# A change to a kernel

A Trainium2 kernel in raw Bass. Each change is traced through the code before it is run; then its result is given, and at the end why.

## The inputs

From the reference program:

~~~python
D_MODEL = 1024
BATCH = 1
SEQ = 256
DEPTH = 2
GRID_W = 64
CTX_LEN = 256
N_MOD = 6
EPS = 1e-6
N_EVEN = (DEPTH + 1) // 2
N_ODD = DEPTH // 2
MLA_HEADS = 8
MLA_NOPE = 64
MLA_ROPE = 32
MLA_V = 64
MLA_Q_RANK = 256
MLA_KV_RANK = 128
MLA_SCALE = (MLA_NOPE + MLA_ROPE) ** -0.5
CONV_CH = 512
CONV_WIDTH = 31
AB_IN = MLA_Q_RANK + MLA_KV_RANK + MLA_ROPE + 2 * CONV_CH
AB_MIX = MLA_HEADS * MLA_V + CONV_CH
ROPE_BASE = 10000.0
Q_BLOCK = 128
HG_HEADS = 8
HG_DK = 128
HG_DV = D_MODEL // HG_HEADS
HG_F = HG_HEADS * HG_DK
HG_V = HG_HEADS * HG_DV
HG_IN = 3 * HG_F + 2 * HG_V
HG_CHUNK = 64
PEER_HEADS = 8
PEER_NKEYS = 128
PEER_EXPERTS = PEER_NKEYS * PEER_NKEYS
PEER_QDIM = 256
PEER_HALF = PEER_QDIM // 2
PEER_TOPK = 16
PEER_BLOCK = 128
kernel_name = 'hybrid_mla_conformer_hgrn2_peer_block'
_drawn_inputs = setup_inputs
def setup_inputs(seed: int = 0) -> dict:
    key = jax.random.key(seed)
    ks = iter(jax.random.split(key, 32))
    def nrm(shape, scale):
        return jax.random.normal(next(ks), shape, jnp.float32) * scale
    def gain(shape):
        return 1.0 + nrm(shape, 0.02)
    d = D_MODEL
    return {
        'x': nrm((BATCH, SEQ, d), 1.0),
        'c': nrm((BATCH, d), 1.0),
        'ctx': nrm((BATCH, CTX_LEN, d), 1.0),
        'c_ctx': nrm((d,), 1.0),
        'ada_w': nrm((DEPTH, d, N_MOD * d), 0.5 * d ** -0.5),
        'ada_b': nrm((DEPTH, N_MOD * d), 0.02),
        'norm1_g': gain((DEPTH, d)),
        'norm2_g': gain((DEPTH, d)),
        'ab_w_in': nrm((N_EVEN, d, AB_IN), d ** -0.5),
        'mla_q_norm_g': gain((N_EVEN, MLA_Q_RANK)),
        'mla_w_uq': nrm((N_EVEN, MLA_Q_RANK, MLA_HEADS * (MLA_NOPE + MLA_ROPE)), MLA_Q_RANK ** -0.5),
        'mla_kv_norm_g': gain((N_EVEN, MLA_KV_RANK)),
        'mla_w_ukv': nrm((N_EVEN, MLA_KV_RANK, MLA_HEADS * (MLA_NOPE + MLA_V)), MLA_KV_RANK ** -0.5),
        'conv_w': nrm((N_EVEN, CONV_WIDTH, CONV_CH), CONV_WIDTH ** -0.5),
        'conv_b': nrm((N_EVEN, CONV_CH), 0.02),
        'conv_ln_g': gain((N_EVEN, CONV_CH)),
        'conv_ln_b': nrm((N_EVEN, CONV_CH), 0.02),
        'ab_w_out': nrm((N_EVEN, AB_MIX, d), AB_MIX ** -0.5),
        'hg_w_in': nrm((N_ODD, d, HG_IN), d ** -0.5),
        'hg_lower_bound': nrm((DEPTH, 2, HG_F), 0.1),
        'hg_norm_g': gain((N_ODD, HG_V)),
        'hg_w_out': nrm((N_ODD, HG_V, d), HG_V ** -0.5),
        'peer_w_q': nrm((DEPTH, d, PEER_HEADS * PEER_QDIM), d ** -0.5),
        'peer_sub_keys': nrm((DEPTH, PEER_HEADS, 2, PEER_NKEYS, PEER_HALF), PEER_HALF ** -0.5),
        'peer_u': nrm((DEPTH, PEER_EXPERTS, d), d ** -0.5),
        'peer_v': nrm((DEPTH, PEER_EXPERTS, d), 0.25),
        'final_norm_g': gain((d,)),
    }
def setup_inputs(seed=0):
    import zlib
    import numpy as np
    out = dict(_drawn_inputs(seed))
    spreads = {}
    factors = {'ctx': 3.041,
     'norm1_g': 5.707,
     'norm2_g': 6.083,
     'mla_q_norm_g': 8.0,
     'mla_kv_norm_g': 8.0,
     'conv_b': 8.0,
     'conv_ln_g': 8.0,
     'conv_ln_b': 8.0,
     'hg_lower_bound': 3.781,
     'hg_norm_g': 8.0,
     'final_norm_g': 2.8}
    for name, (base, spread) in spreads.items():
        noise = np.random.default_rng([zlib.crc32(name.encode()), seed]).standard_normal(out[name].shape)
        drawn = base * np.exp(spread * noise) if base else spread * noise
        out[name] = __import__('jax').numpy.asarray(drawn.astype(out[name].dtype))
    for name, factor in factors.items():
        out[name] = (out[name] * factor).astype(out[name].dtype)
    return out
~~~

## The kernel

This version passes the check below. Parts that the changes do not touch are left out, as marked.

~~~python
import concourse.bass as bass
from concourse import mybir
from contextlib import ExitStack
FP32 = mybir.dt.float32
U32 = mybir.dt.uint32
ALU = mybir.AluOpType
ACT = mybir.ActivationFunctionType
AX = mybir.AxisListType.X
P = 128
D = 1024
KT = D // P
T = 256
N2 = 2 * T
EPS = 1e-6
MOD_TILES = 6 * KT
HEADS = 8
NOPE, ROPE, VDIM = 64, 32, 64
QK = NOPE + ROPE
MLA_SCALE = QK ** -0.5
CONV_T = 4
TAPS = 31
HALO = TAPS // 2
CHUNK = 64
TOPK = 16
RING = 4
# ... lines 26 to 31 stand in the diff
        self.eng, self.sem, self.base, self.n = eng, sem, base, 0
    def __call__(self, ins):
        self.n += 1
        ins.then_inc(self.sem, 1)
        self.eng.wait_ge(self.sem, self.base + self.n)
def build(nc, t, out):
    with ExitStack() as whole:
        def sem(name):
            return whole.enter_context(nc.semaphore(name))
        def sb(name, shape, dt=FP32, ctx=whole):
            return ctx.enter_context(nc.sbuf_tensor(name, shape, dt))
        def ps(name, shape, ctx):
            return ctx.enter_context(nc.psum_tensor(name, shape, FP32))
        xT = sb("xT", [P, KT, N2])
        cst = sb("cst", [P, C_END])
        ones = sb("ones", [P, P])
        vecs = sb("vecs", [P, 128])
        modT = sb("modT", [P, 2, 6, KT, 2])
        gainT = sb("gainT", [P, 2, 2, KT, 2])
        wring = sb("wring", [P, RING, KT * P])
        ident = cst[:, C_ID:C_ID + P]
        V_N1, V_N2, V_FIN, V_QG, V_KVG, V_CB, V_LNG, V_LNB, V_HGN = 0, 16, 32, 40, 42, 43, 47, 51, 55
# ... lines 54 to 61 stand in the diff
            first[name] = g
            g += n
        def load_tile(sp, name, i, g):
            if g >= RING:
                sp.wait_ge(acc_ready, g - (RING - 1))
            sp.dma_start(wring[:, g % RING, :], t[name][i]).then_inc(w_loaded[g % RING], 16)
        def lin_ahead(sp, which):
            if which + 1 < len(lin):
                name, n = lin[which]
                for j in range(RING):
                    load_tile(sp, lin[which + 1][0], j, first[name] + n + j)
        def lin_loads(sp, which):
            name, n = lin[which]
            for i in range(RING, n):
                load_tile(sp, name, i, first[name] + i)
            lin_ahead(sp, which)
        def lin_matmuls(pe, which, psum, rhs, n_cols, after=None):
            name, n = lin[which]
            g0 = first[name]
            for i in range(n):
                j = i % RING
                pe.wait_ge(w_loaded[j], 16 * ((g0 + i) // RING + 1))
                pe.wait_ge(acc_free, g0 + i + 1)
                for k in range(KT):
                    last = nc.tensor.matmul(psum[:, j, 0:n_cols], wring[:, j, k * P:(k + 1) * P],
                                            rhs(k), start=(k == 0), stop=(k == KT - 1))
                last.then_inc(acc_ready, 1)
                if after:
                    after(i)
        def lin_evac(eng, which, one):
            name, n = lin[which]
            g0 = first[name]
            for i in range(n):
                eng.wait_ge(acc_ready, g0 + i + 1)
                one(i, i % RING).then_inc(acc_free, 1)
        def lin_done(eng, which, tiles=None):
            name, n = lin[which]
            eng.wait_ge(acc_free, RING + first[name] + (tiles or n))
        s_xT, s_const, s_cond, s_sc, s_mod = sem("s_xT"), sem("s_const"), sem("s_cond"), sem("s_sc"), sem("s_mod")
        a_loaded = [sem(f"a_loaded{j}") for j in range(RING)]
        a_ready, a_copied, a_turned = sem("a_ready"), sem("a_copied"), sem("a_turned")
        GROUPS = 6 * D // 512
        FIRST = RING
        assert FIRST * 512 == 2 * D
        cond = ExitStack()
        scT = sb("scT", [P, KT, 2], ctx=cond)
        adab = sb("adab", [P, 2, MOD_TILES], ctx=cond)
        def mod_finish(chain, l, parts, columns):
            n0, n = parts[0] * KT, len(parts) * KT
            chain(nc.vector.tensor_tensor(modT[:, l].rearrange("p m k c -> p (m k) c")[:, n0:n0 + n], columns,
                                          adab[:, l, n0:n0 + n].unsqueeze(2).broadcast_to([P, n, 2]), ALU.add))
            for w in range(2):
                if 3 * w + 1 in parts:
                    gain = vecs[:, (V_N1, V_N2)[w] + 8 * l:][:, 0:8].unsqueeze(2).broadcast_to([P, KT, 2])
                    chain(nc.vector.scalar_tensor_tensor(
                        out=gainT[:, l, w], in0=modT[:, l, 3 * w + 1], scalar=1.0, in1=gain,
                        op0=ALU.add, op1=ALU.mult))
        def first_modulation(aw):
            with ExitStack() as c:
                rows = sb("rows", [P, FIRST, 512], ctx=c)
                pm = ps("pm", [P, FIRST, 512], c)
                pt = ps("pt", [P, 4 * FIRST, 2], c)
                block = c.enter_context(nc.Block())
                @block.sync
                def _(sp):
                    sp.dma_start(scT[:], t["cT"]).then_inc(s_cond, 16)
                    sp.dma_start(aw[:, 0, :], t["ada_w"][0]).then_inc(a_loaded[0], 16)
                    sp.dma_start(cst[:], t["consts"]).then_inc(s_const, 16)
                    sp.dma_start(vecs[:, 0:63], t["vecs"]).then_inc(s_const, 16)
                    sp.dma_start(adab[:].rearrange("p l n -> p (l n)"), t["ada_b"]).then_inc(s_const, 16)
                    for j in range(1, FIRST):
                        sp.dma_start(aw[:, j, :], t["ada_w"][j]).then_inc(a_loaded[j], 16)
                    sp.dma_start(xT[:], t["xT"]).then_inc(s_xT, 16)
                    for j in range(RING):
                        load_tile(sp, lin[0][0], j, j)
                    for j in range(FIRST):
                        sp.wait_ge(a_ready, j + 1)
                        sp.dma_start(aw[:, j, :], t["ada_w"][FIRST + j]).then_inc(a_loaded[j], 16)
                    sp.wait_ge(s_xT, 16)
                @block.gpsimd
# ... lines 142 to 144 left out
                def _(act):
                    act.wait_ge(s_cond, 16)
                    nc.scalar.activation(scT[:], scT[:], ACT.Silu).then_inc(s_sc, 1)
                @block.tensor
                def _(pe):
# ... lines 150 to 155 left out
                    pe.wait_ge(s_sc, 1)
# ... lines 157 to 168 left out
                def _(dve):
                    chain = Chain(dve, s_mod)
                    chain(nc.vector.memset(rows[:], 0.0))
                    dve.sem_inc(acc_free, RING)
# ... lines 173 to 179 left out
        sq_ready, sum_ready, rs_ready, y_ready, root_ready = (sem(f"norm_{x}") for x in ("sq", "sum", "rs", "y", "root"))
        def norm_phase(tag, src, dst, cols, l, w, c0=0, scratch=None):
            n = norms["done"]
            norms["done"] += 1
            with ExitStack() as c:
                if scratch is None:
                    sq = sb(f"{tag}_sqb", [P, KT, cols], ctx=c)
                    rs = sb(f"{tag}_rsb", [P, cols], ctx=c)
# ... lines 188 to 191 left out
                def affine(eng, k):
                    for c2 in range(cols // T):
# ... lines 194 to 207 left out
                def _(act):
                    for k in range(KT):
                        nc.scalar.activation(sq[:, k], src[:, k, c0:c0 + cols], ACT.Square).then_inc(sq_ready, 1)
# ... lines 211 to 216 left out
                def _(pe):
                    for k in range(KT):
                        pe.wait_ge(sq_ready, KT * n + k + 1)
                        last = nc.tensor.matmul(pn[:, 0:cols], ones[:], sq[:, k], start=(k == 0), stop=(k == KT - 1))
                    last.then_inc(sum_ready, 1)
                @block.vector
                def _(dve):
                    dve.wait_ge(sum_ready, n + 1)
                    nc.vector.tensor_scalar(rs[:], pn[:, 0:cols], 1.0 / D, EPS, ALU.mult, ALU.add).then_inc(rs_ready, 1)
# ... lines 226 to 228 left out
                    for k in range(KT):
                        nc.vector.tensor_tensor(dst[:, k, 0:cols], src[:, k, c0:c0 + cols], rs[:], ALU.mult).then_inc(y_ready, 1)
# ... lines 231 to 235 left out
        def residual_evac(psum, cols, l, part):
            def one(i, j):
                for c2 in range(cols // T):
# ... lines 239 to 245 left out
        with ExitStack() as c0:
            mix = sb("mix", [P, KT, N2], ctx=c0)
            with ExitStack() as c1:
                cT = sb("cT", [P, 12, N2], ctx=c1)
                with ExitStack() as c:
                    hT = sb("hT0", [P, KT, N2], ctx=c)
                    aw = sb("aw", [P, RING, KT * 512], ctx=c)
                    first_modulation(aw)
                    norm_phase("n0", xT, hT, N2, 0, 0)
                    part = sb("mod_part", [P, RING, 2, 512], ctx=c)
                    pl = ps("pl0", [P, RING, 512], c)
                    pc = ps("pc0", [P, 4 * (GROUPS - FIRST), 2], c)
                    m_part, m_used, m_turned, m_fin = (sem(f"mod0_{x}") for x in ("part", "used", "turned", "fin"))
                    m_loaded = [sem(f"mod0_loaded{j}") for j in range(RING)]
# ... lines 260 to 265 left out
                    def _(pool):
                        for n, g in enumerate(later):
                            if n >= RING:
                                pool.wait_ge(m_used, n - RING + 1)
                                pool.dma_start(aw[:, n % RING, :], t["ada_w"][g]).then_inc(m_loaded[n % RING], 16)
                    @block.vector
                    def _(dve):
                        for n in range(len(later)):
                            if n < RING:
                                dve.wait_ge(a_loaded[n], 32)
                            else:
                                dve.wait_ge(m_loaded[n % RING], 16)
                            if n >= RING:
                                dve.wait_ge(m_turned, n - RING + 1)
                            for k in range(KT):
                                for x in range(2):
                                    w, to = aw[:, n % RING, k * 512:(k + 1) * 512], part[:, n % RING, x, :]
# ... lines 283 to 290 left out
                            dve.sem_inc(m_used, 1)
# ... lines 292 to 294 left out
                    def _(pe):
                        def turn(i):
                            n = i - 3
                            if 0 <= n < len(later):
                                pe.wait_ge(m_used, n + 1)
                                for q in range(4):
                                    for x in range(2):
                                        last = nc.tensor.matmul(pc[:, 4 * n + q, x:x + 1],
                                                                part[:, n % RING, x, q * P:(q + 1) * P],
                                                                ones[:, 0:1], start=True, stop=True)
                                last.then_inc(m_turned, 1)
                        lin_matmuls(pe, 0, pl, lambda k: hT[:, k, :], N2, after=turn)
                    @block.scalar
                    def _(act):
                        lin_evac(act, 0, lambda i, j: nc.scalar.copy(cT[:, i:i + 1, :], pl[:, j:j + 1, :]))
                mla_phase(nc, t, sem, sb, ps, cT, mix, cst, vecs, ones, ident,
                          (V_QG, V_KVG, V_CB, V_LNG, V_LNB), scT, mod_finish)
            with ExitStack() as c:
                pl = ps("pl1", [P, RING, 512], c)
# ... lines 314 to 324 left out
        uv_loaded = [sem(f"uv_loaded{j}") for j in range(SLOTS)]
        def peer_layer(l):
            which = {0: 2, 1: 6}[l]
            peer_phase(nc, t, sem, sb, ps, xT, modT, cst, ident, l, norm_phase, load_tile, lin_ahead, which,
                       first[lin[which][0]], w_loaded, wring, acc_ready, acc_free, uv_loaded)
        peer_layer(0)
        hgrn_phase(nc, t, sem, sb, ps, xT, modT, cst, vecs, ones, ident, norm_phase, lin_loads,
                   lin_matmuls, lin_evac, lin_done, residual_evac, V_HGN)
        peer_layer(1)
        s_out = sem("s_out")
# ... lines 335 to 342 left out
def mla_phase(nc, t, sem, sb, ps, cT, mix, cst, vecs, ones, ident, cols, scT, mod_finish):
    V_QG, V_KVG, V_CB, V_LNG, V_LNB = cols
    rope_rows = slice(NOPE, QK)
    with ExitStack() as c:
# ... lines 347 to 354 left out
        m1_loaded = [sem(f"m1_loaded{j}") for j in range(2)]
        m1_ready, m1_copied, m1_turned, m1_done = (sem(f"m1_{x}") for x in ("ready", "copied", "turned", "done"))
        s_w = sem("mla_w")
        s_act, s_pe, s_dve, s_pool = sem("mla_act"), sem("mla_pe"), sem("mla_dve"), sem("mla_pool")
        s_q, s_qe, s_k, s_ke, s_v = (sem(f"mla_{x}") for x in ("q", "qe", "k", "ke", "v"))
        with ExitStack() as c2:
# ... lines 361 to 369 left out
            pq = ps("mla_pq", [P, 3, 512], c2)
# ... lines 371 to 385 left out
            def _(act):
                nc.scalar.activation(lat[:], cT[:, 0:3, :], ACT.Square).then_inc(s_act, 1)
                nc.scalar.copy(KS[rope_rows, 0:T], cT[QK:P, 3, 0:T]).then_inc(s_act, 1)
                act.wait_ge(s_dve, 2)
                nc.scalar.activation(rs[:], rs[:], ACT.Sqrt).then_inc(s_act, 1)
                for h in range(HEADS):
                    act.wait_ge(s_q, h + 1)
                    nc.scalar.copy(Q[:, h, :], pq[0:QK, h % 3, :])
                    nc.scalar.copy(QS[rope_rows, h, :], pq[QK:P, h % 3, 0:T]).then_inc(s_qe, 1)
                for m in range(4):
                    act.wait_ge(s_v, m + 1)
                    nc.scalar.copy(V[:, m, :], pq[:, (HEADS + m) % 3, :]).then_inc(s_qe, 1)
            @block.tensor
            def _(pe):
# ... lines 400 to 405 left out
                for h in range(HEADS):
                    if h >= 3:
                        pe.wait_ge(s_qe, h - 2)
                    for k in range(2):
                        last = nc.tensor.matmul(pq[:, h % 3, :], wuq[:, k, h * P:(h + 1) * P], lat[:, k, :],
                                                start=(k == 0), stop=(k == 1))
                    last.then_inc(s_q, 1)
# ... lines 413 to 418 left out
                for m in range(4):
                    pe.wait_ge(s_qe, HEADS + m - 2)
                    nc.tensor.matmul(pq[:, (HEADS + m) % 3, :], lat[:, 2, m * P:(m + 1) * P], wuv[:],
                                     start=True, stop=True).then_inc(s_v, 1)
            @block.vector
            def _(dve):
# ... lines 425 to 442 left out
                def rope(h):
                    dve.wait_ge(s_qe, h + 1)
# ... lines 445 to 456 left out
        with ExitStack() as c2:
# ... lines 458 to 468 left out
            at = {x: sem(f"att_{x}") for x in ("s", "mx", "nmx", "exp", "t", "copied", "o", "rd", "norm", "sg", "gated", "conv")}
# ... lines 470 to 473 left out
            def keys(m):
# ... lines 475 to 481 left out
            def _(pe):
# ... lines 483 to 499 left out
                for u in range(len(units) + 2):
                    modulation(3 * u)
                    if u < len(units):
                        m, h = units[u]
                        lo, hi = keys(m)
# ... lines 505 to 509 left out
                    if 1 <= u <= len(units):
                        v = u - 1
                        lo, hi = keys(units[v][0])
# ... lines 513 to 519 left out
                    if u >= 2:
                        v = u - 2
                        m, h = units[v]
                        lo, hi = keys(m)
# ... lines 524 to 535 left out
            def _(act):
                nc.scalar.activation(sg[:].rearrange("p a b n -> p (a b n)"),
                                     cT[:, 8:12, :].rearrange("p a n -> p (a n)"), ACT.Sigmoid).then_inc(at["sg"], 1)
                for u in range(len(units) + 1):
                    if u < len(units):
                        lo, hi = keys(units[u][0])
# ... lines 542 to 548 left out
                    if u >= 1:
                        v = u - 1
                        lo, hi = keys(units[v][0])
# ... lines 552 to 554 left out
                        nc.scalar.copy(probT[:, v % 2, lo:hi, :], pT[:, v % 2, lo:hi, :]).then_inc(at["copied"], 1)
                    if u in copied_at:
# ... lines 557 to 560 left out
                        nc.scalar.copy(rows[0:2, g % 2, :], pm[0:2, g % 2, :]).then_inc(m1_copied, 1)
            @block.vector
            def _(dve):
# ... lines 564 to 569 left out
                for u in range(len(units) + 2):
                    if u < len(units):
                        lo, hi = keys(units[u][0])
# ... lines 573 to 584 left out
                                                        ALU.mult, ALU.add).then_inc(at["conv"], 1)
                            else:
                                dve.wait_ge(at["conv"], CONV_T * (u - 1) + i + 1)
                                nc.vector.scalar_tensor_tensor(out=conv[:, i], in0=src, scalar=w, in1=conv[:, i],
                                                               op0=ALU.mult, op1=ALU.add).then_inc(at["conv"], 1)
                    if u >= 2:
                        v = u - 2
                        m, h = units[v]
                        dve.wait_ge(at["exp"], v + 1)
                        nc.vector.reciprocal(rden[:, v % 2:v % 2 + 1], den[:, v % 2:v % 2 + 1]).then_inc(at["rd"], 1)
                        dve.wait_ge(at["o"], v + 1)
                        dve.wait_ge(at["rd"], v + 1)
                        nc.vector.tensor_scalar(O[:, m, h * VDIM:(h + 1) * VDIM], pO[:, v % 2, 0:VDIM],
                                                rden[:, v % 2:v % 2 + 1], None, ALU.mult).then_inc(at["norm"], 1)
                dve.wait_ge(m1_turned, GROUPS)
                mod_finish(Chain(dve, m1_done), 1, range(6), turned)
        with ExitStack() as c2:
            sq = sb("conv_sq", [P, CONV_T, N2], ctx=c2)
            rs = sb("conv_rs", [P, N2], ctx=c2)
            pOT = ps("pOT", [P, 4, 512], c2)
            pL = ps("pL", [P, 2, 512], c2)
            ot, ln_pe, ln_dve, ln_act = sem("ot"), sem("ln_pe"), sem("ln_dve"), sem("ln_act")
            cv = conv[:].rearrange("p c s n -> p c (s n)")
            block = c2.enter_context(nc.Block())
            @block.tensor
            def _(pe):
                for i in range(CONV_T):
                    last = nc.tensor.matmul(pL[:, 0], ones[:], cv[:, i], start=(i == 0), stop=(i == CONV_T - 1))
                last.then_inc(ln_pe, 1)
                for k in range(4):
                    for m in range(4):
                        last = nc.tensor.transpose(pOT[:, k, m * P:(m + 1) * P], O[:, m, k * P:(k + 1) * P], ident)
                    last.then_inc(ot, 1)
                for i in range(CONV_T):
                    pe.wait_ge(ln_act, i + 1)
                    last = nc.tensor.matmul(pL[:, 1], ones[:], sq[:, i], start=(i == 0), stop=(i == CONV_T - 1))
                last.then_inc(ln_pe, 1)
            @block.vector
            def _(dve):
                chain = Chain(dve, ln_dve)
                dve.wait_ge(ln_pe, 1)
                for i in range(CONV_T):
                    chain(nc.vector.scalar_tensor_tensor(out=cv[:, i], in0=pL[:, 0], scalar=-1.0 / 512,
                                                         in1=cv[:, i], op0=ALU.mult, op1=ALU.add))
                dve.wait_ge(ln_pe, 2)
                chain(nc.vector.tensor_scalar(rs[:], pL[:, 1], 1.0 / 512, EPS, ALU.mult, ALU.add))
                dve.wait_ge(ln_act, CONV_T + 1)
                chain(nc.vector.reciprocal(rs[:], rs[:]))
                for i in range(CONV_T):
                    chain(nc.vector.tensor_tensor(cv[:, i], cv[:, i], rs[:], ALU.mult))
                for k in range(4):
                    dve.wait_ge(ot, k + 1)
                    nc.vector.tensor_copy(mix[:, k, :], pOT[:, k, :])
            @block.scalar
            def _(act):
                for i in range(CONV_T):
                    act.wait_ge(ln_dve, i + 1)
                    nc.scalar.activation(sq[:, i], cv[:, i], ACT.Square).then_inc(ln_act, 1)
                act.wait_ge(ln_dve, CONV_T + 1)
                nc.scalar.activation(rs[:], rs[:], ACT.Sqrt).then_inc(ln_act, 1)
                for i in range(CONV_T):
                    act.wait_ge(ln_dve, CONV_T + 3 + i)
                    nc.scalar.activation(mix[:, 4 + i, :], cv[:, i], ACT.Silu, scale=vecs[:, V_LNG + i:V_LNG + i + 1],
                                         bias=vecs[:, V_LNB + i:V_LNB + i + 1])
def peer_phase(nc, t, sem, sb, ps, xT, modT, cst, ident, l, norm_phase, load_tile, lin_ahead, which, g0,
               w_loaded, wring, acc_ready, acc_free, uv_loaded):
    blocks = (4, 2)[l]
    cols = blocks * P
    steps = blocks * HEADS
    picks = steps * TOPK
    AHEAD = 2
    HEADS_AHEAD = 1 if blocks == 4 else 2
    SBUFS = HEADS_AHEAD
    LINKS = 24
    SCORES_READ, MAX_KNOWN = 9, 17
    def loads_before(j):
        return 0 if l == 0 else (4 * HEADS * TOPK - j + SLOTS - 1) // SLOTS
    with ExitStack() as c:
        Y = sb(f"Y{l}", [P, blocks, D], ctx=c)
        hT = sb(f"h2T{l}", [P, KT, cols], ctx=c)
# ... lines 665 to 670 stand in the diff
        diag = sb(f"diag{l}", [P, DIAGS, P], ctx=c)
        rest = sb(f"rest{l}", [P, 2, P], ctx=c)
        sv = sb(f"sv{l}", [P, 2, TOPK], ctx=c)
        si = sb(f"si{l}", [P, 2, TOPK], U32, ctx=c)
        sif = sb(f"sif{l}", [P, 2, TOPK], ctx=c)
        cand = sb(f"cand{l}", [P, TOPK, TOPK], ctx=c)
        cand2 = sb(f"cand2{l}", [P, TOPK, TOPK], ctx=c)
        pos = sb(f"pos{l}", [P, TOPK], U32, ctx=c)
        pij = sb(f"pij{l}", [P, 2, TOPK], U32, ctx=c)
        pf = sb(f"pf{l}", [P, 2, TOPK], ctx=c)
        hot = sb(f"hot{l}", [P, 2, TOPK, TOPK], ctx=c)
        e2 = sb(f"e2{l}", [P, 2, TOPK], ctx=c)
        idx = sb(f"idx{l}", [P, steps, TOPK], U32, ctx=c)
        gate = sb(f"gate{l}", [P, steps, TOPK], ctx=c)
        nmax = sb(f"nmax{l}", [P, steps], ctx=c)
        den = sb(f"den{l}", [P, steps], ctx=c)
        dots = sb(f"dots{l}", [P, 2, TOPK], ctx=c)
        gelu = sb(f"gelu{l}", [P, DIAGS], ctx=c)
        coef = sb(f"coef{l}", [P, DIAGS], ctx=c)
        pY = ps(f"pY{l}", [P, 2, D], c)
        pq = ps(f"pq{l}", [P, 2, 512], c)
        psc = ps(f"psc{l}", [P, blocks, 2, P], c)
        iota = cst[:, C_IOTA:C_IOTA + TOPK]
# ... lines 694 to 713 stand in the diff
            for n in range(picks):
                s, k = divmod(n, TOPK)
                if k == 0:
                    pool.wait_ge(s_top, (s + 1) * LINKS)
                if n >= SLOTS:
                    pool.wait_ge(s_pick, n - SLOTS + 1)
                nc.gpsimd.indirect_dma_start(
                    out=uv[:, n % SLOTS, :], out_offset=None, in_=t[f"uv{l}"],
                    in_offset=bass.IndirectOffsetOnAxis(ap=idx[:, s, k:k + 1], axis=0)
                ).then_inc(uv_loaded[n % SLOTS], 16)
        @block.tensor
# ... lines 725 to 738 stand in the diff
                for b in range(blocks):
                    for i in range(2):
                        last = nc.tensor.matmul(psc[:, b, i, :], qT[:, i, b * P:(b + 1) * P], keys[:, h % 2, i, :],
                                                start=True, stop=True)
                last.then_inc(s_sc, 1)
            def turn_back(b):
                pe.wait_ge(s_added, 7 * blocks + b + 1)
                if b >= 1:
                    pe.wait_ge(s_out, b)
                for k in range(KT):
                    last = nc.tensor.transpose(turned(b)[:, k, :], Y[:, b, k * P:(k + 1) * P], ident)
                last.then_inc(s_turned, 1)
            queries(0, 0)
            queries(0, 1)
            scores(0)
            for n in range(2 * blocks):
                if n >= 2:
                    pe.wait_ge(s_tre, n - 1)
                for k in range(4):
                    last = nc.tensor.transpose(pY[:, n % 2, k * P:(k + 1) * P],
                                               hT[:, 4 * (n % 2) + k, (n // 2) * P:(n // 2 + 1) * P], ident)
                last.then_inc(s_tr, 1)
            for h in range(1, HEADS_AHEAD):
                queries(h, 0)
                queries(h, 1)
                scores(h)
            pe.wait_ge(s_tre, 2 * blocks)
            for n in range(picks):
                s, k = divmod(n, TOPK)
                h, b = divmod(s, blocks)
                if h + HEADS_AHEAD < HEADS:
                    if (b, k) == (0, 4):
                        queries(h + HEADS_AHEAD, 0)
                    if (b, k) == (0, 12):
                        queries(h + HEADS_AHEAD, 1)
                    if (b, k) == (1, 4):
                        scores(h + HEADS_AHEAD)
                if h == HEADS - 1 and b >= 1 and k == 13:
                    turn_back(b - 1)
                pe.wait_ge(s_diag, n + 1)
                if k == 0 and s >= 2:
                    pe.wait_ge(s_added, s - 1)
                for half in range(2):
                    last = nc.tensor.matmul(pY[:, s % 2, half * 512:(half + 1) * 512], diag[:, n % DIAGS, :],
                                            uv[:, n % SLOTS, D + half * 512:D + (half + 1) * 512],
                                            start=(k == 0), stop=(k == TOPK - 1), skip_group_check=True)
                last.then_inc(s_pick, 1)
            turn_back(blocks - 1)
# ... lines 787 to 796 stand in the diff
                    act.wait_ge(s_top, ((h - SBUFS + 1) * blocks - 1) * LINKS + SCORES_READ)
                nc.scalar.copy(S[:, h % SBUFS], psc[:]).then_inc(s_sce, 1)
            def exponentials(s):
                act.wait_ge(s_top, s * LINKS + MAX_KNOWN)
                nc.scalar.activation(gate[:, s, :], gate[:, s, :], ACT.Exp, bias=nmax[:, s:s + 1],
                                     accum_out=den[:, s:s + 1]).then_inc(s_exp, 1)
            queries(0, 0)
            queries(0, 1)
            scores(0)
            for n in range(2 * blocks):
                act.wait_ge(s_tr, n + 1)
                nc.scalar.copy(H2[:, n // 2, (n % 2) * 512:(n % 2 + 1) * 512], pY[:, n % 2, 0:512]).then_inc(s_tre, 1)
            for h in range(1, HEADS_AHEAD):
                queries(h, 0)
                queries(h, 1)
                scores(h)
            for s in range(AHEAD):
                exponentials(s)
            for n in range(picks):
                s, k = divmod(n, TOPK)
                h, b = divmod(s, blocks)
                if h + HEADS_AHEAD < HEADS:
                    if (b, k) == (0, 8):
                        queries(h + HEADS_AHEAD, 0)
                    if (b, k) == (1, 0):
                        queries(h + HEADS_AHEAD, 1)
                    if (b, k) == (1, 8):
                        scores(h + HEADS_AHEAD)
                r = n % DIAGS
                act.wait_ge(s_dot, n + 1)
                nc.scalar.activation(gelu[:, r:r + 1], dots[:, s % 2, k:k + 1], ACT.Gelu).then_inc(s_gelu, 1)
                if k == 0:
                    act.wait_ge(s_gate, s + 1)
                act.wait_ge(s_gelu, n + 1)
                nc.scalar.activation(coef[:, r:r + 1], gelu[:, r:r + 1], ACT.Copy, scale=gate[:, s, k:k + 1]).then_inc(s_coef, 1)
                if n >= DIAGS:
                    act.wait_ge(s_pick, n - DIAGS + 1)
                act.wait_ge(s_coef, n + 1)
                nc.scalar.activation(diag[:, r, :], ident, ACT.Copy, scale=coef[:, r:r + 1]).then_inc(s_diag, 1)
                if k == 13 and s + AHEAD < steps:
                    exponentials(s + AHEAD)
        @block.vector
        def _(dve):
            v = nc.vector
            q4 = [P, 2, TOPK, TOPK]
            cf, cf2 = (x[:].rearrange("p a b -> p (a b)") for x in (cand, cand2))
            links = {"n": 0}
            def link(ins):
                links["n"] += 1
                ins.then_inc(s_top, 1)
            def linked():
                if links["n"]:
                    dve.wait_ge(s_top, links["n"])
            def topk(s, part):
                h, b = divmod(s, blocks)
                scored = S[:, h % SBUFS, b]
                top = gate[:, s, :]
                if part == 0:
                    dve.wait_ge(s_sce, h + 1)
                    linked()
                    link(v.max(out=sv[:, 0, 0:8], in_=scored[:, 0]))
                    linked()
                    link(v.max_index(out=si[:, 0, 0:8], in_max=sv[:, 0, 0:8], in_values=scored[:, 0]))
                if part == 1:
                    linked()
                    link(v.match_replace(out=rest[:, 0], in_to_replace=sv[:, 0, 0:8], in_values=scored[:, 0], imm_value=NEG))
                    link(v.max(out=sv[:, 1, 0:8], in_=scored[:, 1]))
                if part == 2:
                    linked()
                    link(v.max(out=sv[:, 0, 8:16], in_=rest[:, 0]))
                    link(v.max_index(out=si[:, 1, 0:8], in_max=sv[:, 1, 0:8], in_values=scored[:, 1]))
                if part == 3:
                    linked()
                    link(v.match_replace(out=rest[:, 1], in_to_replace=sv[:, 1, 0:8], in_values=scored[:, 1], imm_value=NEG))
                    link(v.max_index(out=si[:, 0, 8:16], in_max=sv[:, 0, 8:16], in_values=rest[:, 0]))
                if part == 4:
                    linked()
                    link(v.max(out=sv[:, 1, 8:16], in_=rest[:, 1]))
                if part == 5:
                    linked()
# ... lines 877 to 966 left out
def hgrn_phase(nc, t, sem, sb, ps, xT, modT, cst, vecs, ones, ident, norm_phase, lin_loads, lin_matmuls,
# ... lines 968 to 970 left out
    with ExitStack() as c:
        QG = sb("QG", [P, 2 * HEADS, T], ctx=c)
        OT = QG[:, 0:HEADS, :]
        with ExitStack() as c1:
# ... lines 975 to 988 left out
            with ExitStack() as c2:
                hT = sb("h1T", [P, KT, N2], ctx=c2)
                norm_phase("n1", xT, hT, N2, 1, 0)
# ... lines 992 to 997 left out
                pl = ps("plh", [P, RING, 512], c2)
                pi = ps("pi", [P, 2, 512], c2)
                s_w, s_wi, s_lb, s_e, s_i, s_ie, s_ln = (sem(f"hg_{x}") for x in ("w", "wi", "lb", "e", "i", "ie", "ln"))
# ... lines 1001 to 1011 left out
                def _(pe):
                    def values(half):
                        pe.wait_ge(s_wi, 16 * (half + 1))
                        for m in range(4):
# ... lines 1016 to 1018 left out
                            for k in range(KT):
                                last = nc.tensor.matmul(pi[:, n % 2, :], hT[:, k, m * P:(m + 1) * P], wi[:, k, :],
                                                        start=(k == 0), stop=(k == KT - 1))
                            last.then_inc(s_i, 1)
                    lin_matmuls(pe, 3, pl, lambda k: hT[:, k, :], N2)
                    values(0)
                    lin_matmuls(pe, 4, pl, lambda k: hT[:, k, 0:T], T)
                    values(1)
                @block.scalar
                def _(act):
# ... lines 1029 to 1034 left out
                    def values_evac(half):
                        for m in range(4):
                            act.wait_ge(s_i, 4 * half + m + 1)
                            nc.scalar.copy(VI[:, m, half * 512:(half + 1) * 512],
                                           pi[:, m % 2, :]).then_inc(s_ie, 1)
                    values_evac(0)
                    lin_evac(act, 4, lambda i, j: nc.scalar.copy(QG[:, i:i + 1, :], pl[:, j:j + 1, 0:T]))
# ... lines 1042 to 1072 left out
            with ExitStack() as c2:
# ... lines 1074 to 1084 left out
                s = {x: sem(f"gla_{x}") for x in ("zero", "pt", "kot", "pa", "am", "ds", "c", "o", "oc", "ex", "qk", "kin", "dec")}
# ... lines 1086 to 1096 left out
                def _(act):
# ... lines 1098 to 1111 left out
                    for h in range(HEADS + 1):
                        if h + AHEAD < HEADS:
                            exponentials(h + AHEAD)
                        if h < HEADS:
                            for d in two:
# ... lines 1117 to 1119 left out
                                nc.scalar.copy(koT[h % 2][d][:], pK[d][:]).then_inc(s["kot"], 1)
                        if h >= 1:
                            act.wait_ge(s["o"], h)
                            nc.scalar.copy(OT[:, h - 1], pO[:, 0:T]).then_inc(s["oc"], 1)
# ... lines 1124 to 1162 left out
                def _(pe):
# ... lines 1164 to 1171 left out
                    def output(h):
# ... lines 1173 to 1181 left out
                        for d in two:
                            for i in range(4):
                                ch = ORDER[d][CTX_CHUNKS + i]
                                cols = slice(ch * CHUNK, (ch + 1) * CHUNK)
                                last = nc.tensor.matmul(pO[:, cols], ST[e][d][:, 3 + i, :], qin[:, h % (2 + AHEAD), d, cols],
# ... lines 1187 to 1213 left out
        with ExitStack() as c1:
            sq = sb("osq", [P, HEADS, T], ctx=c1)
            on = sb("on", [P, HEADS, T], ctx=c1)
            M = T // P
# ... lines 1218 to 1220 left out
            pl = ps("plo", [P, RING, 512], c1)
            pR = ps("pR", [P, HEADS * M], c1)
            r_sq, r_sum, r_root, r_dve, r_gated = (sem(f"r_{x}") for x in ("sq", "sum", "root", "dve", "gated"))
            r_diag, r_wide, r_on = sem("r_diag"), sem("r_wide"), sem("r_on")
# ... lines 1225 to 1237 left out
            def _(dve):
# ... lines 1239 to 1244 left out
                for q in range(PAIRS):
                    cols = slice(2 * M * q, 2 * M * (q + 1))
                    v.tensor_tensor(diag[:, cols], ident.unsqueeze(1).broadcast_to([P, 2 * M, P]),
                                    rs[:, cols].unsqueeze(2).broadcast_to([P, 2 * M, P]), ALU.mult).then_inc(r_diag, 1)
# ... lines 1249 to 1273 left out
def host_arrays(a):
# ... lines 1275 to 1279 left out
    def cols(v):
# ... lines 1281 to 1287 left out
    o["ada_b"] = cols(f["ada_b"].reshape(-1))
    w = f["ab_w_in"][0]
    kr = w[:, 384:416]
    o["w_in"] = tiles(np.concatenate([w[:, :384], w[:, 320:384], kr, swapped(kr), w[:, 416:]], axis=1))
# ... lines 1292 to 1299 left out
    o["w_out"] = tiles(f["ab_w_out"][0])
    hg = f["hg_w_in"][0]
    o["hg_zz"] = tiles(hg[:, 1024:3072])
    o["hg_qg"] = tiles(np.concatenate([hg[:, 0:1024], hg[:, 4096:5120]], axis=1))
    o["hg_i"] = hg[:, 3072:4096].reshape(KT, P, D).transpose(1, 0, 2)
    o["hg_out"] = tiles(f["hg_w_out"][0])
    o["hg_lb"] = f["hg_lower_bound"].reshape(2, 2, KT, P).transpose(3, 0, 1, 2)
    for l in range(2):
        o[f"peer_q{l}"] = tiles(f["peer_w_q"][l])
        o[f"keys{l}"] = f["peer_sub_keys"][l].reshape(16, P, P).transpose(2, 0, 1)
        o[f"uv{l}"] = np.concatenate([f["peer_u"][l], f["peer_v"][l]], axis=1)
    o["vecs"] = np.concatenate([cols(f[k].reshape(-1)) for k in (
# ... lines 1312 to 1341 left out
~~~

## The check

Each version is built for the chip and then run in the instruction-level simulator with its race detector on. The run must end, and the outputs must be finite and agree with the reference within bounds. A version can fail by a data race, a semaphore race, a deadlock, NaN or inf, wrong values, a read of memory that it has not written, or a refusal by the build. The simulator fills memory that was never written with NaN and refuses most reads of bytes that still belong to an earlier tile.

## Change 1, to the kernel above

~~~diff
--- before.py
+++ after.py
@@ -26,6 +26,7 @@
 NEG = -3.0e38
 C_ID, C_MASK, C_IOTA, C_COS, C_SIN, C_END = 0, 128, 384, 400, 656, 912
 SLOTS = 8
+HELD = (8, 12)
 DIAGS = 8
 class Chain:
     def __init__(self, eng, sem, base=0):
@@ -54,8 +55,8 @@
         w_loaded = [sem(f"w_loaded{j}") for j in range(RING)]
         acc_ready = sem("acc_ready")
         acc_free = sem("acc_free")
-        lin = [("w_in", 12), ("w_out", 8), ("peer_q0", 16),
-               ("hg_zz", 16), ("hg_qg", 16), ("hg_out", 8), ("peer_q1", 16)]
+        lin = [("w_in", 12), ("w_out", 8), ("peer_q0", 16 - HELD[0]),
+               ("hg_zz", 16), ("hg_qg", 16), ("hg_out", 8), ("peer_q1", 16 - HELD[1])]
         first = {}
         g = 0
         for name, n in lin:
@@ -665,6 +666,7 @@
         norm_phase(f"np{l}", xT, hT, cols, l, 1)
         H2 = sb(f"H2{l}", [P, blocks, D], ctx=c)
         uv = sb(f"uv{l}", [P, SLOTS, 2 * D], ctx=c)
+        held = sb(f"held{l}", [P, HELD[l], KT * P], ctx=c)
         qT = sb(f"qT{l}", [P, 2, cols], ctx=c)
         keys = sb(f"keys{l}", [P, 2, 2, P], ctx=c)
         S = sb(f"S{l}", [P, SBUFS, blocks, 2, P], ctx=c)
@@ -694,20 +696,28 @@
         s_tr, s_tre, s_sc, s_sce, s_top, s_hot, s_exp, s_den, s_gate = (
             sem(f"p{l}_{x}") for x in ("tr", "tre", "sc", "sce", "top", "hot", "exp", "den", "gate"))
         s_keys = [sem(f"p{l}_keys{j}") for j in range(2)]
+        s_held, s_q, s_qe = sem(f"p{l}_held"), sem(f"p{l}_q"), sem(f"p{l}_qe")
         s_dot, s_gelu, s_coef, s_diag, s_pick, s_added, s_turned, s_out = (
             sem(f"p{l}_{x}") for x in ("dot", "gelu", "coef", "diag", "pick", "added", "turned", "out"))
         block = c.enter_context(nc.Block())
         def turned(b):
             return pq[:].rearrange("p a (k n) -> p (a k) n", n=P)
+        def in_ring(j):
+            return j if j < RING else j - HELD[l]
+        def is_held(j):
+            return RING <= j < RING + HELD[l]
         @block.sync
         def _(sp):
-            for h in range(HEADS):
-                if h >= 2:
-                    sp.wait_ge(s_sc, h - 1)
+            for h in range(2):
+                sp.dma_start(keys[:, h], t[f"keys{l}"][:, 2 * h:2 * h + 2, :]).then_inc(s_keys[h], 16)
+            for j in range(HELD[l]):
+                sp.dma_start(held[:, j, :], t[f"peer_q{l}"][RING + j]).then_inc(s_held, 16)
+            for h in range(2, HEADS):
+                sp.wait_ge(s_sc, h - 1)
                 sp.dma_start(keys[:, h % 2], t[f"keys{l}"][:, 2 * h:2 * h + 2, :]).then_inc(s_keys[h % 2], 16)
-                if h >= 2:
-                    for j in (2 * h, 2 * h + 1):
-                        load_tile(sp, f"peer_q{l}", j, g0 + j)
+                for j in (2 * h, 2 * h + 1):
+                    if not is_held(j):
+                        load_tile(sp, f"peer_q{l}", j, g0 + in_ring(j))
             lin_ahead(sp, which)
         @block.gpsimd
         def _(pool):
@@ -725,14 +735,23 @@
         def _(pe):
             def queries(h, i):
                 j = 2 * h + i
-                pe.wait_ge(w_loaded[(g0 + j) % RING], 16 * ((g0 + j) // RING + 1))
-                pe.wait_ge(acc_free, RING + g0 + j - 1)
+                g = g0 + in_ring(j)
+                if is_held(j):
+                    pe.wait_ge(s_held, 16 * HELD[l])
+                    w = held[:, j - RING, :]
+                else:
+                    pe.wait_ge(w_loaded[g % RING], 16 * (g // RING + 1))
+                    w = wring[:, g % RING, :]
+                if h >= 1:
+                    pe.wait_ge(s_qe, j - 1)
                 for k in range(KT):
-                    last = nc.tensor.matmul(pq[:, i, 0:cols], wring[:, (g0 + j) % RING, k * P:(k + 1) * P], hT[:, k, :],
+                    last = nc.tensor.matmul(pq[:, i, 0:cols], w[:, k * P:(k + 1) * P], hT[:, k, :],
                                             start=(k == 0), stop=(k == KT - 1))
-                last.then_inc(acc_ready, 1)
+                last.then_inc(s_q, 1)
+                if not is_held(j):
+                    pe.sem_inc(acc_ready, 1)
             def scores(h):
-                pe.wait_ge(acc_free, RING + g0 + 2 * h + 2)
+                pe.wait_ge(s_qe, 2 * h + 2)
                 pe.wait_ge(s_keys[h % 2], 16 * (h // 2 + 1))
                 if h >= 1:
                     pe.wait_ge(s_sce, h)
@@ -787,10 +806,12 @@
         @block.scalar
         def _(act):
             def queries(h, i):
-                act.wait_ge(acc_ready, g0 + 2 * h + i + 1)
+                act.wait_ge(s_q, 2 * h + i + 1)
                 if h >= 1:
                     act.wait_ge(s_sc, h)
-                nc.scalar.copy(qT[:, i, :], pq[:, i, 0:cols]).then_inc(acc_free, 1)
+                nc.scalar.copy(qT[:, i, :], pq[:, i, 0:cols]).then_inc(s_qe, 1)
+                if not is_held(2 * h + i):
+                    act.sem_inc(acc_free, 1)
             def scores(h):
                 act.wait_ge(s_sc, h + 1)
                 if h >= SBUFS:
~~~

### Trace

1. Hunks in order.
   - `HELD = (8, 12)` is new, and the `lin` counts become 16 - 8 = 8 for peer_q0 and 16 - 12 = 4 for peer_q1.
   - SBUF `held{l}` is added, [P, HELD[l], 1024] fp32.
   - Semaphores `s_held`, `s_q` and `s_qe` are added per layer, with helpers `in_ring` and `is_held`.
   - SP now loads keys 0 and 1, then the held tiles, then the rest of the keys and the ring tiles that are not held.
   - PE `queries` takes weights from `held` or `wring`. Its last matmul increments `s_q`, and a separate `pe.sem_inc(acc_ready, 1)` follows for ring tiles. `scores` waits on `s_qe`.
   - ACT `queries` waits `s_q` and increments `s_qe` on the copy, with a separate `act.sem_inc(acc_free, 1)` for ring tiles.

2. Does the ring stay aligned? `first` becomes w_in 0, w_out 12, peer_q0 20, hg_zz 28, hg_qg 44, hg_out 60, peer_q1 68. All are multiples of 4, so `j = i % RING` in `lin_matmuls` still names slot (g0 + i) % 4. Layer 0 keeps j = 0..3 and 12..15 in the ring as indices 0..3 and 4..7. Layer 1 keeps only j = 0..3, since 4..15 are held. The counts 8 and 4 match.

3. Does `held` fit in layer 0? Bytes per partition:
   - Whole kernel: xT 16384, cst 3648, ones 512, vecs 512, modT 768, gainT 256, wring 16384, giving 38464. If scT and adab are still open, 448 more.
   - Layer: Y, hT and H2 49152, uv 65536, held 32768, qT 4096, keys 2048, S 4096, diag 4096, rest 1024. sv, si and sif 384; cand and cand2 2048; pos, pij and pf 320; hot 2048; e2 128. idx and gate 4096; nmax, den and dots 384; gelu and coef 64. This gives 172288.
   - The total is 210752, or 211200 with scT and adab. The Trainium skill gives about 208 KiB usable, about 212,800 bytes, so the printed tensors fit by about 1.6 KB. Layer 1 adds 16384 for `held`, but Y, hT and H2 halve, saving 24576, so it is smaller.

4. Are the held tiles read before they land? Layer 0 sends eight DMAs, each adding 16 to `s_held`, and PE waits 16 * 8 = 128. That is the full sum, so completion order does not matter. Layer 1 waits 192 for twelve. Tile `RING + j` goes to slot j and PE reads `held[:, j - RING]`: j = 4 reads slot 0 and j = 11 reads slot 7. The names agree, and the fp32 SBUF operand is the same kind as the ring slice.

5. Is `pq` protected without the old `acc_free` wait? `queries(1, 0)` has j = 2 and waits `s_qe` >= 1, the copy of j = 0 from the same bank. `queries(7, 1)` has j = 15 and waits 14, the copy of j = 13. `scores(h)` waits 2h + 2, so both halves of qT are written; at h = 7 that is 16. ACT waits `s_q` >= 2h + i + 1, attached to the last matmul, and `s_sc` >= h before rewriting qT. These increments ride on the producing instructions, so these accesses are ordered.

6. Could SP and PE wait on each other? SP at h = 6 waits `s_sc` >= 5, then `load_tile` for j = 12 with g = 24 waits `acc_ready` >= 21, reached after `queries(0, 0)`. PE needs j = 12 only in `queries(6, 0)`, issued during head 5, after `scores(4)`. At h = 7, j = 14 has g = 26 and waits 23, also past. No cycle appears. Keys for h = 2 wait `s_sc` >= 1, so slot 0 has been read.

7. `acc_free` starts at RING plus earlier evacuations, 24 on entry to layer 0. Eight increments make it 32. The hg_zz pass first waits 29 and finds 32. This use lies in a later block, so the detached ACT increment does not by itself expose a copy in flight.

8. What does `pe.sem_inc(acc_ready, 1)` certify? Previously `last.then_inc(acc_ready, 1)` fired on matmul completion. Now `last` carries only `s_q`, and nothing on PE waits for `s_q` before the separate increment. The Trainium skill's PSUM page places semaphore ops among sequencer instructions, which wait only for earlier instructions to be dispatched; such an increment is not a completion signal. So `acc_ready` can rise while the eight matmuls still read `wring`.

9. Which DMA relies on it? Ring loads at h = 6 reuse the slots of j = 0 and 1 (g = 24 and 25). They also follow `sp.wait_ge(s_sc, 5)`. `s_sc` is attached to the score matmuls, and matmuls complete in program order, so reads for heads 0 to 4 are over. The loads at h = 7 follow `s_sc` >= 6 and reuse j = 2 and 3. Those are closed.

10. `lin_ahead(sp, which)` comes next, for layer 0 with `which` = 2. It loads hg_zz tiles at g = 28..31. For g = 28, `load_tile` waits `acc_ready` >= 25 and writes `wring[:, 0, :]`.
   - Slot 0 then holds j = 12 (g = 24), read by `queries(6, 0)`. The increment making `acc_ready` 25 is the detached one after those matmuls.
   - SP's last `s_sc` wait was 6, covering only `scores(5)`. PE issues `queries(6, 0)` after that, so it does not cover this read.
   - SP waits on neither `s_q` nor `s_qe`. No other edge runs from completion of the slot 0 matmuls to the DMA write.
   - The same holds for g = 29, 30 and 31 at `acc_ready` 26, 27 and 28, against j = 13, 14 and 15.

11. Does DMA latency close it? A DMA has a sizeable fixed cost, so the bytes may land after the reads, but that is timing and no semaphore orders the pair. Layer 1 has no such exposure: peer_q1 is last, so `lin_ahead` loads nothing.

12. Do the `w_loaded` waits mix increments? For slot 0, PE waits 16 * (24 // 4 + 1) = 112. The hg_zz load raises it to 128 only after `acc_ready` 25, which PE issues after passing that wait. No semaphore race is visible there.

13. Forecast: counts, space and waits hold. The one open place is the weight ring at the end of layer 0's SP stream, where a detached PE increment releases slots whose matmul reads have not been shown complete. A race detector that tracks completion should report a DMA write to `wring` against a TensorE read. The remaining doubt is whether the simulator treats PE's standalone increment as following completion.

Verdict before the run: it fails with a data race (chance of passing: 27 in 100).

### Result

The version failed with a data race.

~~~text
RaceCondition: Single-core race (core 0)
WRITE(wring) without proper synchronization with prior op READ(wring) which is PE instruction #1536, but this WRITE is only synchronized with PE instructions through #1519. The current op is SDMA packets on HWDGE queue of SP (qSPDynamicHW) engines 0,1,2,3,4,5,6,7,8,9,10,11,12,13,14,15 (#73 on engine 0).
Prior Instruction I-6113 :  PE Matmult wait:S[p0_qe]>=11 out=[dt.float32@pq0_set:[[1024, 128], [1, 512]]] in=[dt.float32@h2T0_set:[[4096, 128], [1, 512]], dt.float32@wring_set:[[4096, 128], [1, 128]]] start_tensor_calc=True stop_tensor_calc=False tile_size=(128, 128) tile_position=(0, 0) 
Current Instruction I-2811 :  SP DMACopy wait:S[acc_ready]>=25 out=[dt.float32@wring_set:[[4096, 128], [1, 1024]]] in=[dt.float32@hg_zz_dram_set:[[1024, 128], [1, 1024]]] queue=qSPDynamicHW mode=Copy oob_is_err=True cce_op=AluOpType.bypass single_packet=False ant_dge_precooked=True  update:S[w_loaded0]+=16
~~~

## Trying a fix

Step 10 found this: the hg_zz DMA I-2811, waiting `acc_ready` >= 25, writes slot 0 of `wring` while matmul I-6113, `queries(6, 0)` with `p0_qe` >= 11, may read it. SP must wait for the attached `s_q`; one wait before `lin_ahead` covers all four slots.

~~~diff
--- before.py
+++ after.py
@@ -719,4 +719,5 @@
                     if not is_held(j):
                         load_tile(sp, f"peer_q{l}", j, g0 + in_ring(j))
+            sp.wait_ge(s_q, 2 * HEADS)
             lin_ahead(sp, which)
         @block.gpsimd
~~~

`s_q` reaches 16 only when the last query matmul completes, so every ring read precedes the four hg_zz loads. Its weights were requested earlier in SP's stream, so no deadlock appears. Ring loads at h = 6 and 7 stay covered by `s_sc`; the detached `acc_free` increments are used only in a later block. No space is added. The remaining risk is a second fault, in layer 1 or a left-out line. Chance of passing: 86 in 100.

The patched version passed the check.

The run confirms that the wait closes the reported race and that no second fault appears; the patched version was not run on a chip. It orders more than needed: the loads at g = 28, 29 and 30 now wait for the last query too, giving up their overlap with the later queries of heads 6 and 7. The detached `pe.sem_inc(acc_ready, 1)` stays; a `pe.wait_ge` on `s_q` in front of it is another place to mend, and was not run.

## Why change 1 failed

The rule, from the Trainium skill's PSUM page: a semaphore op on the sequencer waits only for earlier instructions to be dispatched, so it is not a completion signal. Before the change `last.then_inc(acc_ready, 1)` rode on the last matmul and protected the slots. By that page a chip could be harmed too: the DMA may overwrite weights still being read. How often DMA latency hides it was not run.

The trace in hindsight. Steps 8 and 10 decided it, and they hold. The doubt closing step 13, whether the simulator lets a standalone PE increment follow completion, is settled: its race detector does not. Step 3's total of 210752 bytes covers printed tensors only; the fit is supported by the patched version, which keeps the same buffers. Step 7's detached `acc_free` increment remains in that version and passes.

To carry over. When a matmul's completion increment is moved to a second semaphore, check whether the first one is now raised by a standalone op on the same engine, and follow each access, by a DMA or an engine, that relies on it to see whether another wait covers the completion of that matmul.
